# Hybrid attention, gated MLP, SSD and Hyena blocks with streamed weights

A Trainium2 kernel in Tile, and a series of changes to it. Each change is traced through the code, then its result is given.

The kernel holds activations in SBUF and streams most weights through `Stream`: each unit is loaded into a `raw` tile by DMA, then cut in halves into a rounded `hi` part by the Scalar engine and a residual `lo` part by the Vector engine. Products with the streamed weights run on the Tensor engine as sums of hi and lo products in PSUM tiles of the `mm` pool. Evacuations, norms and attention are Python generators; every four weight tiles `tile` calls `tick`, which advances each generator once in list order. Instructions are therefore written in an order set by ticks, by `yield` counts and by names in `self.flags`, and dependences between engines follow that order. RMS scales are applied late, so head evacuations use `self.vx` and `self.rn` after the norm named "nx".

## The inputs

The reference program's inputs, by name, type and shape:

~~~text
x: float32 [1, 256, 2048]
norm1_g: float32 [2, 2048]
w_in: float32 [2, 2048, 3584]
q_norm_g: float32 [2, 128]
k_norm_g: float32 [2, 128]
sink: float32 [2, 8]
sgu_ln_g: float32 [2, 1024]
sgu_ln_b: float32 [2, 1024]
w_s: float32 [2, 8, 128, 128]
b_s: float32 [2, 8, 128]
attn_out_g: float32 [2, 1024]
sgu_out_g: float32 [2, 1024]
w_o: float32 [2, 2048, 2048]
norm2_g: float32 [2, 2048]
w_up: float32 [2, 2048, 11264]
conv_w: float32 [2, 3, 11264]
conv_b: float32 [2, 11264]
w_down: float32 [2, 5632, 2048]
c_2: float32 [1, 2048]
ctx_2: float32 [1, 256, 2048]
c_ctx_2: float32 [2048]
w_ada_2: float32 [1, 2048, 12288]
b_ada_2: float32 [1, 12288]
norm1_w_2: float32 [1, 2048]
w_in_2: float32 [1, 2048, 5664]
hy_conv_w_2: float32 [1, 3, 3072]
hy_conv_b_2: float32 [1, 3072]
filt_w1_2: float32 [1, 33, 64]
filt_b1_2: float32 [1, 64]
filt_freq_2: float32 [1, 64]
filt_w2_2: float32 [1, 64, 64]
filt_b2_2: float32 [1, 64]
filt_w3_2: float32 [1, 64, 4096]
hy_bias_2: float32 [1, 2, 1024]
hy_norm_w_2: float32 [1, 1024]
ssd_conv_w_2: float32 [1, 3, 1536]
ssd_conv_b_2: float32 [1, 1536]
dt_bias_2: float32 [1, 2, 16]
a_log_2: float32 [1, 2, 16]
ssd_d_2: float32 [1, 16]
ssd_norm_w_2: float32 [1, 1024]
w_out_2: float32 [1, 2048, 2048]
norm2_w_2: float32 [1, 2048]
w_mlp1_2: float32 [1, 2048, 8192]
w_mlp2_2: float32 [1, 8192, 2048]
final_norm_w_2: float32 [2048]
~~~

## The kernel

This version passes the check below. Parts that the changes do not touch are left out, as marked.

~~~python
import math
from contextlib import ExitStack
import numpy as np
import concourse.bass as bass
import concourse.tile as tile
from concourse import mybir
F32 = mybir.dt.float32
F32R = mybir.dt.float32r
ALU = mybir.AluOpType
AF = mybir.ActivationFunctionType
AX = mybir.AxisListType
PSUM = bass.MemoryType.PSUM
P = 128
T = 256
D = 2048
KT = D // P
NH = 8
FF_T = 44
EPS = 1e-6
UNIT = 16
HALF = 8
MAGIC = 12582912.0
TWO_PI = (6.28125, 0.0019350051879882812, 3.0199159819e-07)
PI_LO = 3.1415925
RAW_BUFS = 3
HI_BUFS = 5
LO_BUFS = 4
HI_AHEAD = 4
LO_AHEAD = 3
MM_BUFS = 5
WO_FIRST = 8
LEAD_IN = (4, 2)
LEAD_O = 3
LEAD_UP = 2
LEAD_DOWN = 2
DOWN_MERGED = True
ADA_UP = 0.2
ADA_DOWN = 0.36
FFN_PIECES = [(0, 15), (15, 30), (30, 44)]
def tiles(w, ks, ms):
    K, M = w.shape
    v = w.reshape(K // P, P, M // P, P)
    return v[ks, :, ms, :]
def order_a(m_list, k_list):
    ks = [k for m in m_list for k in k_list]
    ms = [m for m in m_list for k in k_list]
    return ks, ms
def order_b(m_list, k_list):
    ks = [k for k in k_list for m in m_list]
    ms = [m for k in k_list for m in m_list]
    return ks, ms
def order_m(m_list, k_list, first):
    a, b = order_b(m_list[:first], k_list)
    c, d = order_a(m_list[first:], k_list)
    return a + c, b + d
# ... lines 56 to 84 left out
def units_of(a, ks, ms):
    t = tiles(a, np.array(ks), np.array(ms))
    return t.reshape(-1, UNIT, P, P).transpose(0, 2, 1, 3).reshape(-1, P, UNIT * P)
def cols(v):
    v = np.asarray(v, np.float32).reshape(-1, P)
    return v.T
PV = {}
def _pv(name, n):
    PV[name] = (PV["_n"], n)
    PV["_n"] += n
PV["_n"] = 0
for _l in range(2):
    for _n, _c in (
# ... lines 98 to 108 left out
def host(inp):
# ... lines 110 to 125 left out
    out["ctxT"] = np.ascontiguousarray(f["ctx_2"][0].T.reshape(KT, P, T).transpose(1, 0, 2))
    pv = np.zeros((P, PV["_n"]), np.float32)
    def put(name, v):
        o, n = PV[name]
        pv[:, o:o + n] = cols(v)
    for l in range(2):
        for n in ("norm1_g", "norm2_g", "attn_out_g", "sgu_out_g", "q_norm_g", "k_norm_g", "sgu_ln_g", "sgu_ln_b", "conv_b"):
# ... lines 133 to 148 left out
    put("ssd_d", np.repeat(f["ssd_d_2"][0], 64))
    out["pv"] = pv
    bc = lambda v: np.ascontiguousarray(np.broadcast_to(np.asarray(v, np.float32).reshape(1, -1), (P, v.size)))
    out["sink"] = bc(f["sink"].reshape(-1))
    out["bs"] = np.stack([bc(f["b_s"][l]) for l in range(2)])
    out["wsT"] = np.ascontiguousarray(f["w_s"].transpose(0, 3, 1, 2)).reshape(2, P, NH * P)
    out["cvec"] = np.stack([bc(f["c_2"][0]), bc(f["c_ctx_2"])])
    out["dtv"] = np.concatenate([bc(f["dt_bias_2"][0]), bc(f["a_log_2"][0])], axis=1)
# ... lines 157 to 166 left out
def constants():
# ... lines 168 to 173 left out
    s = np.sin(ang).T
    o["rope"] = np.concatenate([np.concatenate([c, c], 0), np.concatenate([s, -s], 0)], 1).astype(np.float32)
    i = np.arange(T)[:, None]
    j = np.arange(T)[None, :]
    m = np.where(np.abs(i - j) <= 128, 0.0, -1e30).astype(np.float32)
    o["mask"] = np.ascontiguousarray(m.reshape(2, P, T).transpose(1, 0, 2))
    o["ident"] = np.eye(P, dtype=np.float32)
    L = T
    w = 2 * np.pi * (np.arange(L) + 0.5) / (2 * L)
# ... lines 183 to 204 left out
def wait(n):
    for _ in range(n):
        yield
def late(n, g):
    yield from wait(n)
    yield from g
class Act:
    def __init__(self, t):
        self.t = t
        self.pend = set()
class Stream:
    def __init__(self, k, units):
# ... lines 217 to 220 left out
        self.dma_pos = 0
        self.hi_done = 0
        self.lo_done = 0
        self.cur = None
        self.cur_id = -1
        self.off = HALF
        self.halves = {}
        self.limit = 1 << 30
    def pump_dma(self, upto=1 << 30, split=None):
        nc = self.k.nc
        while self.dma_pos < min(self.units, self.lo_done // 2 + RAW_BUFS, upto):
            t = self.k.p_raw.tile([P, UNIT * P], F32, tag="raw", name="raw")
            w = self.k.i["wst"][self.dma_pos]
            if split is not None:
                h = HALF * P
                nc.sync.dma_start(out=t[:, :h], in_=w[:, :h])
                split()
                nc.sync.dma_start(out=t[:, h:], in_=w[:, h:])
            else:
                nc.sync.dma_start(out=t, in_=w)
            self.raw[self.dma_pos] = t
            self.dma_pos += 1
    def emit_hi(self):
        u, half = divmod(self.hi_done, 2)
        if u >= self.units:
            return False
        self.pump_dma()
        sl = self.raw[u][:, half * HALF * P:(half + 1) * HALF * P]
        hi = self.k.p_hi.tile([P, HALF, P], F32R, tag="hi", name="hi")
        self.k.nc.scalar.copy(out=hi.rearrange("p a b -> p (a b)"), in_=sl)
        self.his[self.hi_done] = (hi, sl)
        self.hi_done += 1
        return True
    def emit_lo(self):
        if self.lo_done >= 2 * self.units:
            return False
        u, half = divmod(self.lo_done, 2)
        hi, sl = self.his.pop(self.lo_done)
        lo = self.k.p_lo.tile([P, HALF, P], F32R, tag="lo", name="lo")
        self.k.nc.vector.tensor_tensor(
            out=lo.rearrange("p a b -> p (a b)"), in0=sl, in1=hi.rearrange("p a b -> p (a b)").bitcast(F32),
            op=ALU.subtract,
        )
        self.halves[self.lo_done] = (hi, lo)
        self.lo_done += 1
        if half == 1:
            self.raw.pop(u)
            self.pump_dma()
        return True
    def prefetch(self, cur):
        while self.hi_done < min(cur + HI_AHEAD, self.limit):
            if not self.emit_hi():
                break
        while self.lo_done < min(cur + LO_AHEAD, self.limit, self.hi_done):
            if not self.emit_lo():
                break
    def advance(self):
        self.halves.pop(self.cur_id, None)
        self.cur_id += 1
        self.prefetch(self.cur_id)
        self.cur = self.halves[self.cur_id]
        self.off = 0
    def tile(self, n=1):
        if self.off == HALF:
            self.advance()
        if self.off % 4 == 0:
            self.k.tick()
        o = self.off
        self.off += n
        hi, lo = self.cur
        return (
            hi[:, o:o + n].rearrange("p a b -> p (a b)"),
            lo[:, o:o + n].rearrange("p a b -> p (a b)"),
        )
class Prog:
    def __init__(self, tc, i, o, ctx):
        self.tc = tc
        self.nc = tc.nc
        self.i = i
        self.o = o
        self.ctx = ctx
        self.gens = []
        self.flags = set()
        self.rate = 0.0
    def pool(self, name, bufs=1, space=None, ctx=None):
        kw = {"space": space} if space is not None else {}
        return (ctx or self.ctx).enter_context(self.tc.tile_pool(name=name, bufs=bufs, **kw))
    def add(self, g):
        self.gens.append(g)
        return g
    def tick(self):
        for g in list(self.gens):
            try:
                next(g)
            except StopIteration:
                self.gens.remove(g)
    def drain(self, g=None):
        n = 0
        while self.gens if g is None else g in self.gens:
            self.tick()
            n += 1
            assert n < 10000
    def until(self, *names):
        while not all(n in self.flags for n in names):
            yield
    def need(self, act, k):
        n = 0
        while k in act.pend:
            self.tick()
            n += 1
            assert n < 10000, k
    def setup(self, units):
        self.p_const = self.pool("const")
        self.p_raw = self.pool("raw", bufs=RAW_BUFS)
        self.p_hi = self.pool("hi", bufs=HI_BUFS)
        self.p_lo = self.pool("lo", bufs=LO_BUFS)
        self.p_act = self.pool("act")
        self.p_mm = self.pool("mm", bufs=MM_BUFS, space=PSUM)
        self.p_aux = self.pool("aux", bufs=8 - MM_BUFS, space=PSUM)
        self.x = self.p_act.tile([P, KT, T], F32, name="x")
        self.u = [Act(self.p_act.tile([P, KT, 2, T], F32R, name=f"u{n}")) for n in range(2)]
        c = self.p_const
        self.pv = c.tile([P, PV["_n"]], F32, name="pv")
        self.ident = c.tile([P, P], F32, name="ident")
        self.ones = c.tile([P, P], F32, name="ones")
        self.eps = c.tile([P, 1], F32, name="eps")
        self.warm = c.tile([P, 1], F32, name="warm")
        self.acc = c.tile([P, T], F32, name="acc")
        self.vx = c.tile([P, T], F32, name="vx")
        self.rx = c.tile([P, T], F32, name="rx")
        self.vn = c.tile([P, 2], F32, name="vn")
        self.rn = c.tile([P, 2], F32, name="rn")
        self.mod = c.tile([P, 2, 96, 2], F32, name="mod")
        self.hdn = c.tile([64, T], F32, name="hdn")
        self.st = Stream(self, units)
    def col(self, name, j=0):
        o, n = PV[name]
        return self.pv[:, o + j:o + j + 1]
    def mmps(self):
        return self.p_mm.tile([P, 512], F32, tag="mm", name="mm")
    def aux(self):
        return self.p_aux.tile([P, 512], F32, tag="aux", name="aux")
    def mm3(self, d, hi, lo, act, k, first, last):
        nc = self.nc
        self.need(act, k)
        a = act.t[:, k]
        nc.tensor.matmul(d, lhsT=hi, rhs=a[:, 0], start=first, stop=False)
        nc.tensor.matmul(d, lhsT=hi, rhs=a[:, 1], start=False, stop=False)
        nc.tensor.matmul(d, lhsT=lo, rhs=a[:, 0], start=False, stop=last)
    def mm_a(self, ps, act, k, first, last, merged=False, dst=0):
        nc = self.nc
        hi, lo = self.st.tile()
        if merged:
            self.mm3(ps[:, dst * T:(dst + 1) * T], hi, lo, act, k, first, last)
            return
        self.need(act, k)
        a = act.t[:, k]
        nc.tensor.matmul(ps, lhsT=hi, rhs=a.rearrange("p a b -> p (a b)"), start=first, stop=False)
        nc.tensor.matmul(ps[:, T:2 * T], lhsT=lo, rhs=a[:, 0], start=False, stop=last)
    def mm_b(self, pss, act, k, n, first, last):
        nc = self.nc
        hi, lo = self.st.tile(n)
        self.need(act, k)
        for h in range(2):
            ps = pss[h][:, :n * P]
            ah = act.t[:, k, 0, h * P:(h + 1) * P]
            al = act.t[:, k, 1, h * P:(h + 1) * P]
            nc.tensor.matmul(ps, lhsT=ah, rhs=hi, start=first, stop=False)
            nc.tensor.matmul(ps, lhsT=ah, rhs=lo, start=False, stop=False)
            nc.tensor.matmul(ps, lhsT=al, rhs=hi, start=False, stop=last)
    def gemm_a(self, act, ks=range(KT), merged=False):
        return self.gemm_m(1, act, ks, merged)[0]
    def gemm_m(self, count, act, ks=range(KT), merged=False):
        pss = [self.mmps() for _ in range(count)]
        ks = list(ks)
        for n, k in enumerate(ks):
            for ps in pss:
                self.mm_a(ps, act, k, n == 0, n == len(ks) - 1, merged)
        return pss
    def put_hi(self, act, k, src, scale=None):
        nc = self.nc
        d = act.t[:, k, 0]
        if scale is None:
            nc.scalar.copy(out=d, in_=src)
        else:
            nc.scalar.activation(out=d, in_=src, func=AF.Copy, scale=scale)
    def put_lo(self, act, k, src, scale=None):
        nc = self.nc
        d = act.t[:, k]
        if scale is None:
            nc.vector.tensor_tensor(out=d[:, 1], in0=src, in1=d[:, 0].bitcast(F32), op=ALU.subtract)
        else:
            nc.vector.scalar_tensor_tensor(
                out=d[:, 1], in0=src, scalar=scale, in1=d[:, 0].bitcast(F32), op0=ALU.mult, op1=ALU.subtract
            )
        act.pend.discard(k)
    def sq(self, pool, src, first, acc):
        if first:
            self.nc.scalar.activation(out=acc, in_=src, func=AF.Square)
            return None
        s = pool.tile([P, T], F32, tag="sq", name="sq", bufs=2)
        self.nc.scalar.activation(out=s, in_=src, func=AF.Square)
        return s
    def sq_add(self, s, acc):
        if s is not None:
            self.nc.vector.tensor_tensor(out=acc, in0=acc, in1=s, op=ALU.add)
    def norm(self, name, r, acc, n, v=None, nat=None):
        nc = self.nc
        self.flags.discard(name)
        ps = self.aux()
        nc.tensor.matmul(ps[:, :T], lhsT=self.ones, rhs=acc, start=True, stop=True)
        w = T
        if nat is not None:
            for h in range(2):
                nc.tensor.matmul(
                    ps[:, T + h:T + h + 1], lhsT=acc[:, h * P:(h + 1) * P], rhs=self.ones[:, 0:1], start=True, stop=True
                )
        yield
        nc.scalar.activation(out=r, in_=ps[:, :T], func=AF.Sqrt, scale=1.0 / n, bias=self.eps)
        if nat is not None:
            rn, vn = nat
            nc.scalar.activation(out=rn, in_=ps[:, T:T + 2], func=AF.Sqrt, scale=1.0 / n, bias=self.eps)
            nc.vector.tensor_scalar(
                out=vn, in0=ps[:, T:T + 2], scalar1=1.0 / n, scalar2=EPS, op0=ALU.mult, op1=ALU.add
            )
        if v is not None:
            nc.vector.tensor_scalar(out=v, in0=ps[:, :T], scalar1=1.0 / n, scalar2=EPS, op0=ALU.mult, op1=ALU.add)
        yield
        nc.vector.reciprocal(out=r, in_=r)
        if nat is not None:
            nc.vector.reciprocal(out=rn, in_=rn)
        self.flags.add(name)
    def warm_sqrt(self):
        self.nc.scalar.activation(out=self.warm, in_=self.eps, func=AF.Sqrt)
    def load_x(self):
        nc = self.nc
        nc.gpsimd.memset(self.ones, 1.0)
        nc.gpsimd.memset(self.eps, EPS)
        o, n = PV["norm1_g0"]
        assert o == 0
        nc.scalar.dma_start(out=self.pv[:, 0:n], in_=self.i["pv"][:, 0:n])
        xq = lambda q: nc.sync.dma_start(out=self.x[:, 2 * q:2 * q + 2], in_=self.i["xT"][:, 2 * q:2 * q + 2])
        xq(0)
        self.st.pump_dma(1, split=lambda: xq(1))
        xq(2)
        self.st.pump_dma(2, split=lambda: xq(3))
        xq(4)
        self.st.pump_dma(3, split=lambda: xq(5))
        xq(6)
        xq(7)
        self.u[0].pend = set(range(KT))
        self.st.limit = 1
        self.add(self.first_norm())
    def first_norm(self):
        nc = self.nc
        for k in range(KT):
            xk = self.x[:, k]
            g = self.col("norm1_g0", k)
            self.put_hi(self.u[0], k, xk, scale=g)
            self.put_lo(self.u[0], k, xk, scale=g)
            self.st.limit = 2 + (k + 1) // 2
            if k % 2 == 0:
                yield
        self.st.limit = 1 << 30
        for k in range(KT):
            xk = self.x[:, k]
            if k == 0:
                nc.scalar.activation(out=self.acc, in_=xk, func=AF.Square)
            else:
                s = (self.vx, self.rx)[k % 2]
                nc.scalar.activation(out=s, in_=xk, func=AF.Square)
                yield
                nc.vector.tensor_tensor(out=self.acc, in0=self.acc, in1=s, op=ALU.add)
                yield
        yield from wait(2)
        yield from self.norm("nx", self.rx, self.acc, D, v=self.vx, nat=(self.rn, self.vn))
    def mixer(self, l, ps0):
        nc = self.nc
        u0, u1 = self.u
        with ExitStack() as ctx:
            p = self.pool(f"mix{l}", ctx=ctx)
            rope = p.tile([P, 512], F32, name="rope")
            mask = p.tile([P, 2, T], F32, name="mask")
            sink = p.tile([P, NH], F32, name="sink")
            qb = p.tile([P, NH, P], F32, name="qb")
            wsT = p.tile([P, NH, P], F32, name="wsT")
            kg = p.tile([P, 512], F32, tag="pt", name="kg", bufs=1)
            qrot = p.tile([P, NH, T], F32, name="qrot")
            kn = p.tile([P, 2, T], F32, name="kn")
            v = p.tile([P, 2, T], F32, name="v")
            gv = p.tile([P, 2, NH * P], F32, name="gv")
            qs = p.tile([P, 2, NH], F32, name="qs")
            acca = p.tile([P, T], F32, name="acca")
            accs = p.tile([P, T], F32, name="accs")
            fl = lambda n: f"{n}.{l}"
            def tmp(tag, bufs=2):
                return p.tile([P, T], F32, tag=tag, name=tag, bufs=bufs)
            def qk(ps, h, is_q):
                c1 = tmp("c1")
                s = tmp("s", 3)
                nc.scalar.copy(out=c1, in_=ps[:, T:])
                yield
                nc.vector.tensor_tensor(out=s, in0=ps[:, :T], in1=c1, op=ALU.add)
                yield from wait(2)
                yield from self.until(fl("gain"))
                cg = rope if is_q else kg
                if is_q and h >= 6:
                    yield from self.until(fl(f"k{h - 6}"))
                sq = tmp("sq")
                nc.scalar.activation(out=sq, in_=s, func=AF.Square)
                dst = qrot[:, h]
                t2 = tmp("t2")
                nc.vector.tensor_tensor(out=dst, in0=s, in1=cg[:, :T], op=ALU.mult)
                nc.vector.tensor_tensor(out=t2[0:64], in0=s[64:128], in1=cg[64:128, T:], op=ALU.mult)
# ... lines 535 to 537 left out
                a = self.aux()
                if is_q:
                    for b in range(2):
                        nc.tensor.matmul(
# ... lines 542 to 544 left out
                    nc.vector.tensor_copy(out=qs[:, :, h], in_=a[:, 0:2])
                    self.flags.add(fl(f"q{h}"))
                    return
                nc.tensor.matmul(a[:, :T], lhsT=self.ones, rhs=sq, start=True, stop=True)
                yield
                w = kn[:, h - 6]
                nc.vector.tensor_scalar(out=w, in0=a[:, :T], scalar1=1.0 / P, scalar2=None, op0=ALU.mult)
                yield from self.until("nx")
                nc.vector.scalar_tensor_tensor(out=w, in0=self.vx, scalar=EPS, in1=w, op0=ALU.mult, op1=ALU.add)
                yield from wait(2)
# ... lines 555 to 557 left out
                nc.vector.tensor_tensor(out=w, in0=qrot[:, h], in1=w, op=ALU.mult)
                self.flags.add(fl(f"k{h - 6}"))
            def v_ev(pss):
                for b in range(2):
                    nc.scalar.activation(out=v[:, b], in_=pss[b][:, :T], func=AF.Copy, scale=self.rn[:, b:b + 1])
                self.flags.add(fl("v"))
                return
                yield
            def quad(g, b):
                s = p.tile([P, 4, T], F32, tag="s4", name="s4", bufs=1)
                for h2 in range(2):
# ... lines 569 to 575 left out
                    for hh in (2 * h2, 2 * h2 + 1):
                        h = 4 * g + hh
                        nc.vector.scalar_tensor_tensor(
                            out=s[:, hh], in0=a[:, (hh % 2) * T:(hh % 2 + 1) * T], scalar=qs[:, b, h:h + 1],
                            in1=mask[:, b], op0=ALU.mult, op1=ALU.add,
                        )
                mx = p.tile([P, 4], F32, tag="mx", name="mx", bufs=2)
                es = p.tile([P, 4], F32, tag="es", name="es", bufs=2)
                den = p.tile([P, 4], F32, tag="den", name="den", bufs=2)
                yield
                nc.vector.tensor_reduce(out=mx, in_=s, axis=AX.X, op=ALU.max)
                nc.vector.tensor_tensor(out=mx, in0=mx, in1=sink[:, 4 * g:4 * g + 4], op=ALU.max)
                nc.vector.tensor_tensor(out=es, in0=sink[:, 4 * g:4 * g + 4], in1=mx, op=ALU.subtract)
                nc.vector.tensor_scalar(out=mx, in0=mx, scalar1=-1.0, scalar2=None, op0=ALU.mult)
                yield from wait(2)
# ... lines 591 to 603 left out
                pt = p.tile([P, 2, 4, P], F32, tag="pt", name="pt", bufs=1)
                for kb in range(2):
                    a = self.aux()
                    for hh in range(4):
                        nc.tensor.transpose(a[:, hh * P:(hh + 1) * P], s[:, hh, kb * P:(kb + 1) * P], self.ident)
                    yield
                    nc.scalar.copy(out=pt[:, kb].rearrange("p a b -> p (a b)"), in_=a)
                self.flags.add(fl(f"t{g}{b}"))
                yield from wait(2)
                a = self.aux()
# ... lines 614 to 621 left out
                q4 = p.tile([P, 4, P], F32, tag="pt", name="q4", bufs=1)
# ... lines 623 to 630 left out
                for hh in range(4):
# ... lines 632 to 641 left out
                    if b == 1:
                        u1.pend.discard(h)
                self.flags.add(fl(f"o{g}{b}"))
            def attention():
                yield from self.until(*[fl(f"q{h}") for h in range(8)], fl("k0"), fl("k1"), fl("v"))
                e = p.tile([P, 2], F32, name="qe")
                nc.vector.tensor_scalar(out=e, in0=self.vn, scalar1=EPS, scalar2=None, op0=ALU.mult)
# ... lines 649 to 655 left out
                for g in range(2):
                    for b in range(2):
                        self.add(quad(g, b))
                        yield from self.until(fl(f"t{g}{b}"))
                yield from self.until(fl("o11"))
                yield from wait(2)
                yield from self.norm(fl("ra"), acca, acca, NH * P)
            def gate_bias():
                for j in range(2):
                    a = self.aux()
                    nc.tensor.matmul(
                        a, lhsT=self.ones, rhs=wsT[:, 4 * j:4 * j + 4].rearrange("p a b -> p (a b)"), start=True, stop=True
                    )
                    yield
                    for hh in range(4):
                        h = 4 * j + hh
                        nc.vector.scalar_tensor_tensor(
                            out=qb[:, h], in0=a[:, hh * P:(hh + 1) * P], scalar=self.col(f"sgu_ln_b{l}", h), in1=qb[:, h],
                            op0=ALU.mult, op1=ALU.add,
                        )
                    yield
            def gv_ev(pss, n):
# ... lines 678 to 686 left out
                rr = p.tile([P, 2], F32, name="rr")
                mvs = []
                for b in range(2):
                    st = p.tile([P, 2, 6], F32, tag="bn", name="bn", bufs=2)
                    mv = p.tile([P, 2], F32, tag="mv", name="mv", bufs=2)
                    for m in range(2):
                        nc.vector.bn_stats(out=st[:, m], in_=gv[:, b, m * 512:(m + 1) * 512])
                    nc.vector.bn_aggr(out=mv, in_=st)
                    mvs.append(mv)
                yield from wait(2)
# ... lines 697 to 700 left out
                for b in range(2):
# ... lines 702 to 704 left out
                    )
                self.flags.add(fl("ln"))
            def gu_ev(ps, h):
                c1 = tmp("c1")
# ... lines 709 to 714 left out
                nc.scalar.activation(out=s, in_=s, func=AF.Gelu_apprx_tanh)
                while fl("ln") not in self.flags:
                    yield
                    if fl("ln") in self.flags:
                        yield from wait(2)
                a = self.aux()
                for c in range(2):
                    nc.tensor.matmul(
                        a[:, c * P:(c + 1) * P], lhsT=gv[:, c, h * P:(h + 1) * P], rhs=wsT[:, h], start=True, stop=True
                    )
                yield
                t = p.tile([P, 2, P], F32, tag="t2", name="t2", bufs=2)
                for c in range(2):
                    nc.vector.scalar_tensor_tensor(
                        out=t[:, c], in0=a[:, c * P:(c + 1) * P], scalar=self.col(f"sgu_ln_g{l}", h), in1=qb[:, h],
                        op0=ALU.mult, op1=ALU.add,
                    )
# ... lines 732 to 737 left out
                self.put_lo(u1, 8 + h, s, scale=gcol)
                self.sq_add(q, accs)
                if h == NH - 1:
                    yield from wait(2)
                    yield from self.norm(fl("rs"), accs, accs, NH * P)
            u1.pend = set(range(KT))
            def consts():
                if l == 0:
                    yield from wait(5)
                    o, n = PV["norm1_g0"]
                    nc.sync.dma_start(out=self.pv[:, n:], in_=self.i["pv"][:, n:])
                    nc.sync.dma_start(out=self.ident, in_=self.i["ident"])
                nc.sync.dma_start(out=rope, in_=self.i["rope"])
                nc.sync.dma_start(out=mask, in_=self.i["mask"])
                nc.sync.dma_start(out=sink, in_=self.i["sink"][:, l * NH:(l + 1) * NH])
                nc.sync.dma_start(out=qb, in_=self.i["bs"][l].rearrange("p (h q) -> p h q", h=NH))
                nc.sync.dma_start(out=wsT, in_=self.i["wsT"][l].rearrange("p (h q) -> p h q", h=NH))
                yield from wait(6 if l == 0 else 2)
                nc.vector.tensor_scalar(out=kg, in0=rope, scalar1=self.col(f"k_norm_g{l}"), scalar2=None, op0=ALU.mult)
                nc.vector.tensor_scalar(out=rope, in0=rope, scalar1=self.col(f"q_norm_g{l}"), scalar2=None, op0=ALU.mult)
                self.flags.add(fl("gain"))
            self.add(consts())
            if l == 0:
                ps0 = self.gemm_m(LEAD_IN[0], u0)
            else:
                self.add(self.norm("nx", self.rx, self.acc, D, v=self.vx, nat=(self.rn, self.vn)))
            for j in range(10):
                n = 2 * j if ps0 else 0
# ... lines 766 to 784 left out
            def wo_ev(ps, m):
                yield from self.until(fl("ra"), fl("rs"))
                xm = self.x[:, m]
                for d, r in ((0, acca), (1, accs)):
# ... lines 789 to 797 left out
                self.sq_add(q, self.acc)
            self.flags.discard("nx")
            m = 0
            while m < 16:
                n = LEAD_O if m == 0 else 1
                pss = [self.mmps() for _ in range(n)]
# ... lines 804 to 814 left out
    def ffn(self, l, next_gain, ps0):
        nc = self.nc
        u0, u1 = self.u
        with ExitStack() as ctx:
            p = self.pool(f"ffn{l}", ctx=ctx)
            self.add(self.ada(p, l))
            def up_ev(ps, c, res, j):
                h = p.tile([P, T], F32, tag="h", name="h", bufs=3)
                a = p.tile([P, T], F32, tag="a", name="a", bufs=4)
                yield from self.until("nx")
                nc.vector.tensor_tensor(out=h, in0=ps[:, :T], in1=self.rx, op=ALU.mult)
                yield from wait(2)
# ... lines 827 to 839 left out
                if len(res) == 1:
                    yield from wait(2)
                    nc.scalar.activation(out=a, in_=a, func=AF.Silu)
                    self.flags.add((l, c))
                    return
                yield from self.until((l, c - FF_T))
                g = res[0]
                nc.vector.tensor_tensor(out=g, in0=g, in1=a, op=ALU.mult)
# ... lines 848 to 851 left out
            def down_ev(ps, m, last):
                xm = self.x[:, m]
                nc.vector.tensor_tensor(out=xm, in0=xm, in1=ps[:, :T], op=ALU.add)
                if not DOWN_MERGED:
                    nc.vector.tensor_tensor(out=xm, in0=xm, in1=ps[:, T:], op=ALU.add)
                if not last:
                    return
                yield from wait(2)
                if next_gain is not None:
                    self.put_hi(u0, m, xm, scale=self.col(next_gain, m))
                q = self.sq(p, xm, m == 0, self.acc)
# ... lines 863 to 897 left out
    def ada(self, p, l):
# ... lines 899 to 901 left out
        sc = p.tile([P, na, D], F32, name="sc")
# ... lines 903 to 905 left out
        def load():
            nonlocal nxt
            if nxt < len(js):
                t = p.tile([P, D], F32, tag="ad", name="ad", bufs=2)
                nc.sync.dma_start(out=t, in_=self.i["ada"][js[nxt]])
                ring[js[nxt]] = t
                nxt += 1
# ... lines 913 to 923 left out
        for j in js:
            raw = ring.pop(j)
            for hf in range(2):
                for a in range(na):
# ... lines 928 to 931 left out
                    junk = p.tile([P, D // 2], F32, tag="junk", name="junk", bufs=1)
# ... lines 933 to 939 left out
    def modulation(self, a, chunk, dst):
        nc = self.nc
        o, _ = PV["b_ada"]
        m = self.mod[:, a, 16 * chunk:16 * chunk + 16]
        nc.vector.tensor_tensor(out=dst, in0=m[:, :, 0], in1=m[:, :, 1], op=ALU.add)
        nc.vector.tensor_tensor(
            out=dst, in0=dst, in1=self.pv[:, o + 16 * chunk:o + 16 * chunk + 16], op=ALU.add,
        )
    def gain(self, a, chunk, wname, dst):
        o, _ = PV[wname]
        self.modulation(a, chunk, dst)
        self.nc.vector.scalar_tensor_tensor(
            out=dst, in0=dst, scalar=1.0, in1=self.pv[:, o:o + 16], op0=ALU.add, op1=ALU.mult
        )
    def ctx_stats(self, p):
        nc = self.nc
        self.accc = p.tile([P, T], F32, name="accc")
        self.gc = p.tile([P, KT], F32, name="gc")
        self.shc = p.tile([P, KT], F32, name="shc")
        for q in range(4):
            cx = p.tile([P, 4, T], F32, tag="cx", name="cx", bufs=2)
# ... lines 961 to 970 left out
    def ctx_norm(self, p):
# ... lines 972 to 976 left out
        for q in range(4):
            cx = p.tile([P, 4, T], F32, tag="cx", name="cx", bufs=2)
# ... lines 979 to 981 left out
            for k in range(4):
                t = p.tile([P, T], F32, tag="ct", name="ct", bufs=2)
# ... lines 984 to 992 left out
    def filter_mlp(self, p):
        nc = self.nc
        fw = p.tile([64, 131], F32, name="fw")
        ft = p.tile([33, T], F32, name="ft")
# ... lines 997 to 1000 left out
        for n in range(2):
# ... lines 1002 to 1005 left out
            y = p.tile([64, T], F32, tag="fy", name="fy", bufs=2)
            kk = p.tile([64, T], F32, tag="fk", name="fk", bufs=1)
# ... lines 1008 to 1042 left out
    def norm_all(self, p, act, g, sh, burst, per):
# ... lines 1044 to 1048 left out
        for k in range(KT + 2):
            if k < KT:
                t = p.tile([P, T], F32, tag="t2", name="t2", bufs=4)
# ... lines 1052 to 1065 left out
    def block2(self):
        with ExitStack() as ctx:
            p = self.pool("b2", ctx=ctx)
            g1 = p.tile([P, KT], F32, name="g1")
            with ExitStack() as ctx2:
                pp = self.pool("ssd", ctx=ctx2)
                held = self.ssd(pp, g1)
            with ExitStack() as ctx2:
                pp = self.pool("hy", ctx=ctx2)
                self.hyena(pp, g1, held)
    def ssd(self, pp, g1):
# ... lines 1077 to 1079 left out
        xs = pp.tile([P, 8, T], F32, name="xs")
        cT = pp.tile([P, 2, T], F32, name="cT")
        bT = pp.tile([P, 2, T], F32, name="bT")
        st = pp.tile([P, 2, 2, 512], F32, name="st")
        dtl = pp.tile([P, 2, 32], F32, name="dtl")
        acs = pp.tile([P, 2, 32], F32, name="acs")
        acT = pp.tile([32, T], F32, name="acT")
        tri = pp.tile([P, 2, 2, T + 1], F32, name="tri")
        with ExitStack() as ctx3:
            pc = self.pool("ctx", ctx=ctx3)
            gl = pc.tile([P, KT], F32, name="gl")
            shl = pc.tile([P, KT], F32, name="shl")
# ... lines 1092 to 1098 left out
            wd = pc.tile([P, KT, 32], F32, tag="xw", name="wd", bufs=1)
            dtv = pc.tile([P, 64], F32, name="dtv")
# ... lines 1101 to 1103 left out
            wdh = pc.tile([P, KT, 32], F32R, name="wdh")
            wdl = pc.tile([P, KT, 32], F32R, name="wdl")
            bcn = pc.tile([P, 2, 2, P], F32, name="bcn")
            xcn = pc.tile([P, 2, 8 * P], F32, name="xcn")
            dt4 = pc.tile([P, 4, 32], F32, name="dt4")
            dta = pc.tile([P, 4, 32], F32, name="dta")
            wct = pc.tile([P, 2, 32], F32, name="wct")
            def lat_ev(ps, m):
                if m < 8:
                    dst = xs[:, m]
                elif m < 10:
                    dst = bT[:, m - 8]
                else:
                    dst = cT[:, m - 10]
                yield from self.conv(ps[:, :T], m, "ssd", dst, 4)
                yield
                nc.scalar.activation(out=dst, in_=dst, func=AF.Silu)
                self.flags.add(f"lat{m}")
            def ctx_ev(ps, m):
                a = pc.tile([P, T], F32, tag="ca", name="ca", bufs=2)
# ... lines 1124 to 1134 left out
            def dt_gen():
# ... lines 1136 to 1153 left out
                sp = lambda nm: pc.tile([P, 4, 32], F32, tag=nm, name=nm, bufs=1)
# ... lines 1155 to 1211 left out
            def states():
                yield from self.until("dt", *[f"ctx{m}" for m in range(10)])
                for d in range(2):
                    pss = [self.mmps(), self.mmps()]
                    for s in range(2):
                        xw = pc.tile([P, 16, 64], F32, tag="xw", name="xw", bufs=1)
# ... lines 1218 to 1231 left out
            for m in (8, 9):
                ps = self.mmps()
                for k in range(KT):
                    hi, lo = st_.tile()
# ... lines 1236 to 1249 left out
            for m in range(8):
                pl = self.mmps()
                for k in range(KT):
                    hi, lo = st_.tile()
# ... lines 1254 to 1263 left out
        with ExitStack() as ctx3:
            pc = self.pool("lat", ctx=ctx3)
            xn = pc.tile([P, 2, 8 * P], F32, name="xn")
            gm = pc.tile([P, 2, 2, 384], F32, name="gm")
            accg = [self.vx, self.rx]
            def prep():
                def trans(s, q):
                    a = self.aux()
                    for j in range(4):
                        nc.tensor.transpose(a[:, j * P:(j + 1) * P], xs[:, 4 * q + j, s * P:(s + 1) * P], self.ident)
                    yield
                    nc.scalar.copy(out=xn[:, s, q * 512:(q + 1) * 512], in_=a)
# ... lines 1276 to 1291 left out
            def pair(j):
# ... lines 1293 to 1296 left out
                sel = pc.tile([32, 2, P], F32, tag="sel", name="sel", bufs=1)
# ... lines 1298 to 1303 left out
                def bc(hh):
                    h = 2 * j + hh
                    a = self.aux()
                    for d in range(2):
                        r = d * 16 + h
                        nc.tensor.matmul(
                            a[:, d * T:(d + 1) * T], lhsT=self.ident[:32, r:r + 1].to_broadcast([32, P]), rhs=acT,
                            start=True, stop=True,
                        )
                    return a
                def diff(hh, a):
                    h = 2 * j + hh
                    e = pc.tile([P, 2, 384], F32, tag="e", name="e", bufs=2)
                    for d, s, l0, l1, off in parts:
                        nc.vector.tensor_scalar(
                            out=e[:, d, off:off + l1 - l0], in0=a[:, d * T + l0:d * T + l1],
                            scalar1=acs[:, s, d * 16 + h:d * 16 + h + 1], scalar2=0.0, op0=ALU.subtract, op1=ALU.min,
                        )
                    return e
                def weigh(hh, e):
                    h = 2 * j + hh
                    for d, s, l0, l1, off in parts:
                        nc.vector.scalar_tensor_tensor(
                            out=e[:, d, off:off + l1 - l0], in0=e[:, d, off:off + l1 - l0],
                            scalar=dtl[:, s, d * 16 + h:d * 16 + h + 1], in1=gm[:, g, d, off:off + l1 - l0],
                            op0=ALU.mult, op1=ALU.mult,
                        )
                def mix(hh, e):
                    h = 2 * j + hh
                    for n, (d, s, l0, l1, off) in enumerate((parts[0], parts[3], parts[1], parts[2])):
                        nc.tensor.matmul(
                            py[hh * 64:(hh + 1) * 64, l0:l1], lhsT=xn[:, s, h * 64:(h + 1) * 64],
                            rhs=e[:, d, off:off + l1 - l0], start=n == 0, stop=n == 3,
                        )
# ... lines 1338 to 1357 left out
                ef = pc.tile([P, 512], F32, tag="ef", name="ef", bufs=1)
# ... lines 1359 to 1371 left out
            def zg_ev(ps, j):
                g = j // 4
                z = pc.tile([P, T], F32, tag="z", name="z", bufs=2)
# ... lines 1375 to 1407 left out
    def hyena(self, pp, g1, held):
        nc = self.nc
        u0, u1 = self.u
        dft = pp.tile([P, 2, 512], F32, name="dft")
        idft = pp.tile([P, 4, T], F32, name="idft")
        nc.scalar.dma_start(out=dft, in_=self.i["dft"])
        nc.scalar.dma_start(out=idft, in_=self.i["idft"])
        def filt(c, res):
            f3 = pp.tile([64, 512], F32, tag="f3", name="f3", bufs=1)
            wn = pp.tile([P, 2, 2 * P], F32, tag="wn", name="wn", bufs=1)
# ... lines 1418 to 1420 left out
            hw = pp.tile([P, 2, 2, 2, P], F32, tag="hw", name="hw", bufs=1)
            pm = pp.tile([P, 2, 2, 2, P], F32, tag="pm", name="pm", bufs=1)
            kf = pp.tile([P, 2, 2, 2, P], F32, tag="kf", name="kf", bufs=3)
            rn = pp.tile([P, 2], F32, tag="rn", name="rn", bufs=3)
# ... lines 1425 to 1461 left out
        def convs(ps, c, i, res):
            a = pp.tile([P, T], F32, tag="hc", name="hc", bufs=7)
            res.append(a)
            yield from self.conv(ps[:, :T], i * 8 + c, "hy", a, 4)
            self.flags.add(f"hc{c}.{i}")
        def hy(c, fres, cres):
# ... lines 1468 to 1471 left out
            for o in range(2):
# ... lines 1473 to 1475 left out
                zb = pp.tile([P, T], F32, tag="zb", name="zb", bufs=2)
                nc.scalar.activation(out=zb, in_=z, func=AF.Copy, scale=self.col(f"hy_bias{o}", c))
                yield
                zn = pp.tile([P, 2, P], F32, tag="zn", name="zn", bufs=2)
# ... lines 1480 to 1488 left out
                ta = pp.tile([P, 2, 2, P], F32, tag="ta", name="ta", bufs=1)
                tb = pp.tile([P, 2, 2, P], F32, tag="tb", name="tb", bufs=1)
# ... lines 1491 to 1494 left out
                y = pp.tile([P, 4, P], F32, tag="y", name="y", bufs=1)
# ... lines 1496 to 1510 left out
            sq = pp.tile([P, T], F32, tag="hq", name="hq", bufs=1)
# ... lines 1512 to 1541 left out
        def wout_ev(ps, m):
            xm = self.x[:, m]
            nc.vector.scalar_tensor_tensor(
                out=xm, in0=ps, scalar=g1[:, m:m + 1], in1=xm, op0=ALU.mult, op1=ALU.add
            )
            yield
            s = self.sq(pp, xm, m == 0, self.acc)
            yield
            self.sq_add(s, self.acc)
# ... lines 1551 to 1553 left out
        for m in range(nf):
            for k in range(8, 16):
                hi, lo = self.st.tile()
                self.mm3(pss[m], hi, lo, u0, k, k == 8 and m % 2 == 0, False)
        for m in range(nf):
            for k in range(8):
                hi, lo = self.st.tile()
# ... lines 1561 to 1570 left out
    def mlp(self):
        nc = self.nc
        u0, u1 = self.u
        with ExitStack() as ctx:
            p = self.pool("mlp", ctx=ctx)
            g2 = p.tile([P, KT], F32, name="g2")
            gl = p.tile([P, KT], F32, name="gl2")
            shl = p.tile([P, KT], F32, name="shl2")
# ... lines 1579 to 1583 left out
            def up_ev(ps, j):
                c1 = p.tile([P, T], F32, tag="c1", name="c1", bufs=2)
                s = p.tile([P, T], F32, tag="s", name="s", bufs=4)
                nc.scalar.copy(out=c1, in_=ps[:, T:])
                yield
                nc.vector.tensor_tensor(out=s, in0=ps[:, :T], in1=c1, op=ALU.add)
                nc.vector.scalar_tensor_tensor(out=s, in0=s, scalar=0.0, in1=s, op0=ALU.max, op1=ALU.mult)
                yield from wait(2)
                self.put_hi(u0, j, s)
                yield
                self.put_lo(u0, j, s)
            def down_ev(ps, m, last):
                xm = self.x[:, m]
                for h in range(2):
                    nc.vector.scalar_tensor_tensor(
                        out=xm, in0=ps[:, h * T:(h + 1) * T], scalar=g2[:, m:m + 1], in1=xm, op0=ALU.mult, op1=ALU.add
                    )
                if last:
                    yield from wait(2 if m < 15 else 0)
                    s = self.sq(p, xm, m == 0, self.acc)
                    yield
                    self.sq_add(s, self.acc)
# ... lines 1606 to 1644 left out
def kernel(**inputs):
# ... lines 1646 to 1649 left out
    i = {
        n: nc.dram_tensor(f"in_{n}", a.shape, mybir.dt.from_np(a.dtype), kind="ExternalInput").ap()
        for n, a in arrays.items()
    }
    o = {"out": nc.dram_tensor("out", (P, KT, T), F32, kind="ExternalOutput").ap()}
# ... lines 1655 to 1660 left out
~~~

## The check

Each version is built for the chip and then run in the instruction-level simulator with its race detector on. The run must end, and the outputs must be finite and agree with the reference within bounds. A version can fail by a data race (a PSUM bank conflict among them), a semaphore race, a deadlock, NaN or inf, wrong values, a read of memory that it has not written, or a refusal by the build. The simulator fills memory that was never written with NaN and refuses most reads of bytes that still belong to an earlier tile. Tile gives a tile its slot at its first write; tiles of one tag take their slots in the order in which the code first writes them, while other ready work may be reordered; a deadlock over slots is found when the kernel is built.

## Change 1, to the kernel above

This one passes the check and is taken as given; some later changes start from it.

~~~diff
--- before.py
+++ after.py
@@ -34,8 +34,8 @@
 LEAD_UP = 2
 LEAD_DOWN = 2
 DOWN_MERGED = True
-ADA_UP = 0.2
-ADA_DOWN = 0.36
+ADA_UP = 0.17
+ADA_DOWN = 0.5
 FFN_PIECES = [(0, 15), (15, 30), (30, 44)]
 def tiles(w, ks, ms):
     K, M = w.shape
@@ -469,7 +469,7 @@
         xq(6)
         xq(7)
         self.u[0].pend = set(range(KT))
-        self.st.limit = 1
+        self.st.limit = 2
         self.add(self.first_norm())
     def first_norm(self):
         nc = self.nc
~~~

## Change 2, on top of change 1

~~~diff
--- before.py
+++ after.py
@@ -226,15 +226,16 @@
         self.off = HALF
         self.halves = {}
         self.limit = 1 << 30
-    def pump_dma(self, upto=1 << 30, split=None):
+    def pump_dma(self, upto=1 << 30, after=None):
         nc = self.k.nc
         while self.dma_pos < min(self.units, self.lo_done // 2 + RAW_BUFS, upto):
             t = self.k.p_raw.tile([P, UNIT * P], F32, tag="raw", name="raw")
             w = self.k.i["wst"][self.dma_pos]
-            if split is not None:
+            if self.dma_pos == 0:
                 h = HALF * P
                 nc.sync.dma_start(out=t[:, :h], in_=w[:, :h])
-                split()
+                if after is not None:
+                    after()
                 nc.sync.dma_start(out=t[:, h:], in_=w[:, h:])
             else:
                 nc.sync.dma_start(out=t, in_=w)
@@ -461,13 +462,16 @@
         nc.scalar.dma_start(out=self.pv[:, 0:n], in_=self.i["pv"][:, 0:n])
         xq = lambda q: nc.sync.dma_start(out=self.x[:, 2 * q:2 * q + 2], in_=self.i["xT"][:, 2 * q:2 * q + 2])
         xq(0)
-        self.st.pump_dma(1, split=lambda: xq(1))
+        self.st.pump_dma(1, after=lambda: xq(1))
         xq(2)
-        self.st.pump_dma(2, split=lambda: xq(3))
-        xq(4)
-        self.st.pump_dma(3, split=lambda: xq(5))
-        xq(6)
-        xq(7)
+        self.st.pump_dma(2)
+        for q in (3, 4, 5):
+            xq(q)
+        self.st.pump_dma(3)
+        for q in (6, 7):
+            xq(q)
+        nc.sync.dma_start(out=self.pv[:, n:], in_=self.i["pv"][:, n:])
+        nc.sync.dma_start(out=self.ident, in_=self.i["ident"])
         self.u[0].pend = set(range(KT))
         self.st.limit = 2
         self.add(self.first_norm())
@@ -478,7 +482,7 @@
             g = self.col("norm1_g0", k)
             self.put_hi(self.u[0], k, xk, scale=g)
             self.put_lo(self.u[0], k, xk, scale=g)
-            self.st.limit = 2 + (k + 1) // 2
+            self.st.limit += 1
             if k % 2 == 0:
                 yield
         self.st.limit = 1 << 30
@@ -504,6 +508,11 @@
             sink = p.tile([P, NH], F32, name="sink")
             qb = p.tile([P, NH, P], F32, name="qb")
             wsT = p.tile([P, NH, P], F32, name="wsT")
+            nc.sync.dma_start(out=rope, in_=self.i["rope"])
+            nc.sync.dma_start(out=mask, in_=self.i["mask"])
+            nc.sync.dma_start(out=sink, in_=self.i["sink"][:, l * NH:(l + 1) * NH])
+            nc.sync.dma_start(out=qb, in_=self.i["bs"][l].rearrange("p (h q) -> p h q", h=NH))
+            nc.sync.dma_start(out=wsT, in_=self.i["wsT"][l].rearrange("p (h q) -> p h q", h=NH))
             kg = p.tile([P, 512], F32, tag="pt", name="kg", bufs=1)
             qrot = p.tile([P, NH, T], F32, name="qrot")
             kn = p.tile([P, 2, T], F32, name="kn")
@@ -522,10 +531,7 @@
                 yield
                 nc.vector.tensor_tensor(out=s, in0=ps[:, :T], in1=c1, op=ALU.add)
                 yield from wait(2)
-                yield from self.until(fl("gain"))
                 cg = rope if is_q else kg
-                if is_q and h >= 6:
-                    yield from self.until(fl(f"k{h - 6}"))
                 sq = tmp("sq")
                 nc.scalar.activation(out=sq, in_=s, func=AF.Square)
                 dst = qrot[:, h]
@@ -741,22 +747,11 @@
                     yield from wait(2)
                     yield from self.norm(fl("rs"), accs, accs, NH * P)
             u1.pend = set(range(KT))
-            def consts():
-                if l == 0:
-                    yield from wait(5)
-                    o, n = PV["norm1_g0"]
-                    nc.sync.dma_start(out=self.pv[:, n:], in_=self.i["pv"][:, n:])
-                    nc.sync.dma_start(out=self.ident, in_=self.i["ident"])
-                nc.sync.dma_start(out=rope, in_=self.i["rope"])
-                nc.sync.dma_start(out=mask, in_=self.i["mask"])
-                nc.sync.dma_start(out=sink, in_=self.i["sink"][:, l * NH:(l + 1) * NH])
-                nc.sync.dma_start(out=qb, in_=self.i["bs"][l].rearrange("p (h q) -> p h q", h=NH))
-                nc.sync.dma_start(out=wsT, in_=self.i["wsT"][l].rearrange("p (h q) -> p h q", h=NH))
-                yield from wait(6 if l == 0 else 2)
+            def rope_gains():
+                yield from wait(8 if l == 0 else 0)
                 nc.vector.tensor_scalar(out=kg, in0=rope, scalar1=self.col(f"k_norm_g{l}"), scalar2=None, op0=ALU.mult)
                 nc.vector.tensor_scalar(out=rope, in0=rope, scalar1=self.col(f"q_norm_g{l}"), scalar2=None, op0=ALU.mult)
-                self.flags.add(fl("gain"))
-            self.add(consts())
+            self.add(rope_gains())
             if l == 0:
                 ps0 = self.gemm_m(LEAD_IN[0], u0)
             else:
~~~

Constant loads move to `load_x` and the top of `mixer`, `rope_gains` replaces `consts`, `st.limit` grows by one per step, and `qk` loses the `until` waits on `fl("gain")` and `fl(f"k{h - 6}")`. Two things are to be checked: whether `rope_gains` writes `kg` and scales `rope` ahead of every `qk` read, and whether each k head's last read of `qrot[:, h]` precedes the q head's write of that slice.

`self.add(rope_gains())` stands above `ps0 = self.gemm_m(LEAD_IN[0], u0)` and above `for j in range(10):`, and `tick` steps `self.gens` in list order. In layer 0 the four lead-in products use 64 tiles, one tick per four, so 16 ticks pass before a head is evacuated; `wait(8)` ends in the ninth. In layer 1 the first call writes `kg` and scales `rope`, while `qk` reads them on its fourth call. This place holds.

A k head writes `dst = qrot[:, h]` with h 6 or 7 and reads it back in `in0=qrot[:, h], in1=w` only after `self.until("nx")` and `wait(2)`. In layer 0 `first_norm` spends ticks 1 to 38 on its two loops, 39 and 40 waiting and 41 to 43 in `norm`, so that read is not emitted before tick 45.

The ten head products take 160 tiles, 40 ticks. A q head stores its slice on its fourth call, by tick 44, and waits for no k head. One slice serves two heads, so `kn` or `qrot` carries the other head's values.

Verdict: it gives wrong values.

Result: the version gave wrong values.

~~~text
output 0 (1, 256, 2048): relative error 1.239e+00 (under 2e-2 is asked for); farthest at (0, 162, 1604): 8.334722518920898 for -5.005353927612305
~~~

## Change 3, on top of change 1

This one passes the check and is taken as given; a later change starts from it.

~~~diff
--- before.py
+++ after.py
@@ -522,7 +522,6 @@
                 yield
                 nc.vector.tensor_tensor(out=s, in0=ps[:, :T], in1=c1, op=ALU.add)
                 yield from wait(2)
-                yield from self.until(fl("gain"))
                 cg = rope if is_q else kg
                 if is_q and h >= 6:
                     yield from self.until(fl(f"k{h - 6}"))
~~~

## Change 4, to the kernel above

~~~diff
--- before.py
+++ after.py
@@ -489,8 +489,8 @@
             else:
                 s = (self.vx, self.rx)[k % 2]
                 nc.scalar.activation(out=s, in_=xk, func=AF.Square)
-                yield
                 nc.vector.tensor_tensor(out=self.acc, in0=self.acc, in1=s, op=ALU.add)
+            if k > 0:
                 yield
         yield from wait(2)
         yield from self.norm("nx", self.rx, self.acc, D, v=self.vx, nat=(self.rn, self.vn))
~~~

In the second loop of `first_norm`, the add into `self.acc` now follows its square without a `yield`, leaving one `yield` per step after the first. Two things are to be checked: whether each square held in `self.vx` or `self.rx` is added before that buffer is overwritten, and whether `norm` writes `self.rx`, `self.vx`, `self.rn` and `self.vn` before any evacuation reads them.

For odd k the square goes to `self.rx`, for even k to `self.vx`. The add `in0=self.acc, in1=s` is now written directly behind its square in the same call, and the same buffer is next written two steps later. Each add thus precedes the overwrite in emission order, and `self.acc` gets its first value from k = 0 before any add. All 15 adds are emitted before `norm` emits its matmul on `acc`.

The first loop ends in tick 9, where k = 1 is also squared and added. With one `yield` per step k = 15 falls in tick 23; `wait(2)` uses 24 and 25, and `norm` uses 26 to 28 and then sets "nx". With two yields per step that was tick 43. A k head reads `self.vx` behind `self.until("nx")`, and `attention` reads `self.vn` behind `fl("k0")` and `fl("k1")`, set past that wait. `v_ev` reads `self.rn` without a flag, but the weight tiles that bring it on are unchanged, and the writes of `norm`, that of `self.rx` included, move 15 ticks ahead. Both places hold.

Verdict: it passes the check.

Result: the version passed the check.

## Change 5, on top of change 3

~~~diff
--- before.py
+++ after.py
@@ -226,15 +226,16 @@
         self.off = HALF
         self.halves = {}
         self.limit = 1 << 30
-    def pump_dma(self, upto=1 << 30, split=None):
+    def pump_dma(self, upto=1 << 30, after=None):
         nc = self.k.nc
         while self.dma_pos < min(self.units, self.lo_done // 2 + RAW_BUFS, upto):
             t = self.k.p_raw.tile([P, UNIT * P], F32, tag="raw", name="raw")
             w = self.k.i["wst"][self.dma_pos]
-            if split is not None:
+            if self.dma_pos == 0:
                 h = HALF * P
                 nc.sync.dma_start(out=t[:, :h], in_=w[:, :h])
-                split()
+                if after is not None:
+                    after()
                 nc.sync.dma_start(out=t[:, h:], in_=w[:, h:])
             else:
                 nc.sync.dma_start(out=t, in_=w)
@@ -461,13 +462,16 @@
         nc.scalar.dma_start(out=self.pv[:, 0:n], in_=self.i["pv"][:, 0:n])
         xq = lambda q: nc.sync.dma_start(out=self.x[:, 2 * q:2 * q + 2], in_=self.i["xT"][:, 2 * q:2 * q + 2])
         xq(0)
-        self.st.pump_dma(1, split=lambda: xq(1))
+        self.st.pump_dma(1, after=lambda: xq(1))
         xq(2)
-        self.st.pump_dma(2, split=lambda: xq(3))
-        xq(4)
-        self.st.pump_dma(3, split=lambda: xq(5))
-        xq(6)
-        xq(7)
+        self.st.pump_dma(2)
+        for q in (3, 4, 5):
+            xq(q)
+        self.st.pump_dma(3)
+        for q in (6, 7):
+            xq(q)
+        nc.sync.dma_start(out=self.pv[:, n:], in_=self.i["pv"][:, n:])
+        nc.sync.dma_start(out=self.ident, in_=self.i["ident"])
         self.u[0].pend = set(range(KT))
         self.st.limit = 2
         self.add(self.first_norm())
@@ -478,7 +482,7 @@
             g = self.col("norm1_g0", k)
             self.put_hi(self.u[0], k, xk, scale=g)
             self.put_lo(self.u[0], k, xk, scale=g)
-            self.st.limit = 2 + (k + 1) // 2
+            self.st.limit += 1
             if k % 2 == 0:
                 yield
         self.st.limit = 1 << 30
@@ -504,6 +508,11 @@
             sink = p.tile([P, NH], F32, name="sink")
             qb = p.tile([P, NH, P], F32, name="qb")
             wsT = p.tile([P, NH, P], F32, name="wsT")
+            nc.sync.dma_start(out=rope, in_=self.i["rope"])
+            nc.sync.dma_start(out=mask, in_=self.i["mask"])
+            nc.sync.dma_start(out=sink, in_=self.i["sink"][:, l * NH:(l + 1) * NH])
+            nc.sync.dma_start(out=qb, in_=self.i["bs"][l].rearrange("p (h q) -> p h q", h=NH))
+            nc.sync.dma_start(out=wsT, in_=self.i["wsT"][l].rearrange("p (h q) -> p h q", h=NH))
             kg = p.tile([P, 512], F32, tag="pt", name="kg", bufs=1)
             qrot = p.tile([P, NH, T], F32, name="qrot")
             kn = p.tile([P, 2, T], F32, name="kn")
@@ -740,22 +749,11 @@
                     yield from wait(2)
                     yield from self.norm(fl("rs"), accs, accs, NH * P)
             u1.pend = set(range(KT))
-            def consts():
-                if l == 0:
-                    yield from wait(5)
-                    o, n = PV["norm1_g0"]
-                    nc.sync.dma_start(out=self.pv[:, n:], in_=self.i["pv"][:, n:])
-                    nc.sync.dma_start(out=self.ident, in_=self.i["ident"])
-                nc.sync.dma_start(out=rope, in_=self.i["rope"])
-                nc.sync.dma_start(out=mask, in_=self.i["mask"])
-                nc.sync.dma_start(out=sink, in_=self.i["sink"][:, l * NH:(l + 1) * NH])
-                nc.sync.dma_start(out=qb, in_=self.i["bs"][l].rearrange("p (h q) -> p h q", h=NH))
-                nc.sync.dma_start(out=wsT, in_=self.i["wsT"][l].rearrange("p (h q) -> p h q", h=NH))
-                yield from wait(6 if l == 0 else 2)
+            def rope_gains():
+                yield from wait(8 if l == 0 else 0)
                 nc.vector.tensor_scalar(out=kg, in0=rope, scalar1=self.col(f"k_norm_g{l}"), scalar2=None, op0=ALU.mult)
                 nc.vector.tensor_scalar(out=rope, in0=rope, scalar1=self.col(f"q_norm_g{l}"), scalar2=None, op0=ALU.mult)
-                self.flags.add(fl("gain"))
-            self.add(consts())
+            self.add(rope_gains())
             if l == 0:
                 ps0 = self.gemm_m(LEAD_IN[0], u0)
             else:
~~~

Constant loads move to `load_x` and the top of `mixer`, `rope_gains` replaces `consts` with an 8-tick or zero wait, and `st.limit` grows by one per step. Two things are to be checked: whether `rope_gains` writes `kg` and scales `rope` before any `qk` reads them in either layer, and whether the `hi`, `lo` and `raw` slots suffice for the halves that `prefetch` emits under the new limit.

`self.add(rope_gains())` comes before the first product of layer 0 and before the loop that starts the `qk` generators in either layer. In layer 0 `gemm_m` consumes 4 x 16 = 64 tiles at one tick per four tiles; the gains are emitted in tick 9 of those 16, before any head can be evacuated. In layer 1 the wait is zero, so the first call emits both multiplications, and `tick` reaches it ahead of every later generator; `qk` uses `cg` only on its fourth call. The `rope` load is written at the top of `mixer`, ahead of both.

On entering half c, `prefetch` stops at c + 4 `hi` and c + 3 `lo` halves. Four and three are live, against 5 and 4 slots, and the matmuls on half c - 1 are already emitted. The limit only narrows this: it is 2 at c = 0, 4c + 1 after the 2c ticks before half c for c = 1 to 4, and lifted in tick 9, so never below the c + 1 that `self.halves[self.cur_id]` needs. Unit u + 3 is loaded only once `lo_done // 2` exceeds u, so three `raw` slots suffice.

Verdict: it passes the check.

Result: the version passed the check.
